# A change to a kernel

A Trainium2 kernel in raw Bass. Each change is traced through the code before it is run; then its result is given, and at the end why.

## The inputs

From the reference program:

~~~python
D_MODEL = 1024
BATCH = 1
SEQ = 256
DEPTH = 2
D_FF = 2816
GDN_HEADS = 8
GDN_DK = 128
GDN_DV = 128
GDN_CONV = 4
CHUNK = 64
CNV_CH = 1024
CNV_K = 31
W_Q = GDN_HEADS * GDN_DK
W_K = GDN_HEADS * GDN_DK
W_V = GDN_HEADS * GDN_DV
W_Z = GDN_HEADS * GDN_DV
W_BETA = GDN_HEADS
W_A = GDN_HEADS
W_GLU = 2 * CNV_CH
W_GATE = 2 * D_MODEL
SPLITS = [int(s) for s in np.cumsum([W_Q + W_K + W_V, W_Z, W_BETA, W_A, W_GLU])]
P_IN = W_Q + W_K + W_V + W_Z + W_BETA + W_A + W_GLU + W_GATE
RMS_EPS = 1e-6
LN_EPS = 1e-5
DEPTH_2 = 4
N_MIXERS = 3
N_GLA = (DEPTH_2 + 2) // 3
N_MLA = (DEPTH_2 + 1) // 3
N_CONV = DEPTH_2 // 3
ALPHA = (2 * DEPTH_2) ** 0.25
BETA = (8 * DEPTH_2) ** -0.25
PLE_DIM = 256
D_FF_2 = 4 * D_MODEL
MAX_OFFSET = 4096
GLA_HEADS = 4
GLA_DK = D_MODEL // 2 // GLA_HEADS
GLA_DV = D_MODEL // GLA_HEADS
GLA_GATE_RANK = 16
GLA_TAU = 16.0
GLA_HK = GLA_HEADS * GLA_DK
GLA_HV = GLA_HEADS * GLA_DV
GLA_IN = 2 * GLA_HK + GLA_HV + D_MODEL + GLA_GATE_RANK
MLA_V = 128
def setup_inputs(seed=0):
    out = dict(first_inputs(seed))
    for name, value in second_inputs(seed + 1).items():
        if name != "x":
            out[name + "_2"] = value
    return out
def setup_inputs(seed=0):
    import zlib
    import numpy as np
    out = dict(_drawn_inputs(seed))
    spreads = {}
    factors = {'ffn1_norm_pre': 3.005,
     'ffn1_norm_post': 4.3,
     'mix_norm_post': 3.378,
     'gdn_norm_w': 4.89,
     'cnv_pw1_b': 4.12,
     'cnv_ln_g': 4.02,
     'cnv_ln_b': 4.433,
     'cnv_b_o': 2.833,
     'ffn2_norm_pre': 5.16,
     'ffn2_norm_post': 7.564,
     'gla_b_gate_2': 8.0,
     'gla_norm_g_2': 8.0,
     'mla_q_norm_2': 8.0,
     'mla_kv_norm_2': 8.0}
    for name, (base, spread) in spreads.items():
        noise = np.random.default_rng([zlib.crc32(name.encode()), seed]).standard_normal(out[name].shape)
        drawn = base * np.exp(spread * noise) if base else spread * noise
        out[name] = __import__('jax').numpy.asarray(drawn.astype(out[name].dtype))
    for name, factor in factors.items():
        out[name] = (out[name] * factor).astype(out[name].dtype)
    return out
~~~

## The kernel

This version passes the check below. Parts that the changes do not touch are left out, as marked.

~~~python
from contextlib import ExitStack
import numpy as np
import concourse.bass as bass
from concourse import mybir
F32 = mybir.dt.float32
F32R = mybir.dt.float32r
I32 = mybir.dt.int32
ALU = mybir.AluOpType
ACT = mybir.ActivationFunctionType
AX = mybir.AxisListType
P = 128
D = 1024
SEQ = 256
NT = SEQ // P
KC = D // P
# ... lines 16 to 18 left out
LAST = 4
W_BASE, W_TOP = 129024, 228864
BANK = 512
# ... lines 22 to 29 left out
LH, LDV = 4, 256
# ... lines 31 to 36 left out
NORM_SCALE = float(GDK) ** -0.5
# ... lines 38 to 70 left out
def unit_list():
# ... lines 72 to 103 left out
    for i, kind in enumerate(KINDS):
# ... lines 105 to 135 left out
        for c in range(FF2_N + 1):
            if c < FF2_N:
                hidden("mlp_w1_2", i, c * BANK, c * BANK + 256)
# ... lines 139 to 155 left out
    slot, before, turn, after = [], [], [], []
# ... lines 157 to 178 left out
def stage_list():
# ... lines 180 to 197 left out
    for i, kind in enumerate(KINDS):
        tag, mlp, ple = f"{kind}.{i}", f"mlp.{i}", f"ple.{i}"
        then = f"{KINDS[i + 1]}.{i + 1}" if i + 1 < L2 else None
        s += [("begin", tag, prev, None), (kind, tag, i // 3), ("project", tag + ".out", 4, mlp), ("ln", tag, r, mlp),
              ("begin", mlp, tag, None), ("ffn", mlp, FF2_N, 4, None), ("ln", mlp, r + 1, ple),
              ("ple_product", ple), ("begin", ple, mlp, None), ("project", ple + ".g", 0, then), ("ple", ple, i, then)]
        prev, r = ple, r + 2
# ... lines 205 to 229 left out
        both = [group(t, g) for g in range(GROUPS)]
# ... lines 231 to 257 left out
    def up(self, name, *keys, by=1):
        sem = self.sem(name)
        self.count[name] += by
        for key in keys:
            self.at[name, key] = self.count[name]
        return sem, by
    def reached(self, name, key):
        return self.sem(name), self.plan[name, key] if self.plan else 1
def emit(nc, io, plan, last=None):
# ... lines 267 to 272 left out
    ctx = ExitStack()
    with ctx:
        sg = Signals(nc, ctx, plan)
        up, when = sg.up, sg.reached
        def sb(name, shape, dt=F32, stack=ctx):
            return stack.enter_context(nc.sbuf_tensor(name, shape, dt))
        sb("first_gap", [P, 96])
        w_raw = sb("w_raw", [P, NS_IN, UW])
        w_hi = sb("w_hi_part", [P, NS_IN, UW], F32R)
# ... lines 282 to 289 stand in the diff
        row = sb("row", [P, 2, 2, D])
        neghalf = sb("neghalf", [P, 16])
        st = sb("stats", [P, 4, 32])
        above = sb("gdn_above", [P, CH])
        sb("stats_gap", [P, 48])
        ident = const[:, C_ID, :]
        ff = ExitStack()
        hid_hi = sb("hid_hi_part", [P, 2, 4, SEQ], F32R, ff)
        hid_lo = sb("hid_lo_part", [P, 2, 4, SEQ], F32R, ff)
        act_out = sb("act_out", [P, 2, NT, BANK], F32, ff)
        hid = sb("hid", [P, 2, NT, BANK], F32, ff)
        ple_g = sb("ple_g", [P, NT, D], F32, ff)
        ple_y = sb("ple_y", [P, NT, D], F32, ff)
        ple_p = sb("ple_p", [P, 2, SEQ], F32, ff)
        ple_hi = sb("ple_hi_part", [P, 2, SEQ], F32R, ff)
        ple_lo = sb("ple_lo_part", [P, 2, SEQ], F32R, ff)
# ... lines 306 to 331 left out
        W1 = [a.rearrange("p (h k) -> p h k", k=GDK) for b in (xn[:, 0, :], xn[:, 1, :], row[:, 0, 1, :], row[:, 1, 1, :])
              for a in (b[:, 0:BANK], b[:, BANK:])]
# ... lines 334 to 362 left out
        S = [lst[:, :, :], ld[:, :, :], tokens_last(la[:, :, :])]
# ... lines 364 to 410 left out
        def hi_of(s):
            return w_hi[:, s, :] if s < NS_IN else wx_hi[:, s - NS_IN, :]
        def lo_of(s):
            return w_lo[:, s, :] if s < NS_IN else wx_lo[:, s - NS_IN, :]
# ... lines 415 to 417 left out
        ps = ctx.enter_context(nc.psum_tensor("ps", [P, 8, BANK], F32))
        def acc(bank, t):
            return ps[:, bank + 2 * t:bank + 2 * t + 2, :].rearrange("p a b -> p (a b)")
        def heads_in(bank):
            return ps[:, bank, :].rearrange("p (h k) -> p h k", k=P)
        def pair(bank):
            return ps[:, bank:bank + 2, :].rearrange("p a (b c) -> p (a b) c", c=P)
        w_in = [sg.sem(f"w_in{n}") for n in range(NS)]
        PREV = {tag: (prev, key) for name, tag, prev, key in (x for x in STAGES if x[0] == "begin")}
        def turned_bank(t, b):
            return ps[:, 4 + 2 * t + b, :].rearrange("p (c s) -> p c s", s=P)
        def y_bank(tag, t, b):
            n = 2 * t + b if tag.startswith(("gla", "mix")) else 2 * (1 - t) + b
            return ps[:, n, :].rearrange("p (c s) -> p c s", s=P)
        def z_bank(t, b):
# ... lines 433 to 440 stand in the diff
        def wide(ap, n):
            return ap.rearrange("p (a b) -> p a b", b=1).to_broadcast([P, ap.shape[1], n])
        def slot_of(h):
            return (h % 2) * (MH // 2) + h // 2
        def over(ap, n):
            return ap.rearrange("p (a b) -> p a b", a=1).to_broadcast([P, n, ap.shape[1]])
        def by_chunk(ap):
            return ap.rearrange("p (a b) -> p a b", b=CH)
# ... lines 449 to 478 left out
        def _(pe):
            used = [0]
            def mm(out, lhsT, rhs_, start=True, stop=True):
                return nc.tensor.matmul(out, lhsT, rhs_, start=start, stop=stop, skip_group_check=True)
# ... lines 483 to 487 left out
            def feature_chunk(s, out, hi, lo, k_n, first=0, ready=None):
                for k in range(k_n):
# ... lines 490 to 492 left out
                    mm(out, hi_of(s)[:, b], hi[:, k, :], k == 0, False)
                    mm(out, hi_of(s)[:, b], lo[:, k, :], False, False)
                    last_ = mm(out, lo_of(s)[:, b], hi[:, k, :], False, k == k_n - 1)
                return last_
            def row_chunk(s, outs, hi, lo, first, start, stop_, width=BANK, n_out=2, tiles=range(NT)):
                for t in tiles:
                    tok = slice(t * P, (t + 1) * P)
                    for n in range(n_out):
                        c = slice(first + n * width, first + (n + 1) * width)
                        mm(outs(t, n), hi[:, tok], hi_of(s)[:, c], start, False)
                        mm(outs(t, n), hi[:, tok], lo_of(s)[:, c], False, False)
                        last_ = mm(outs(t, n), lo[:, tok], hi_of(s)[:, c], False, stop_)
                return last_
            def row_high(s, out, hi, tok, start):
                for n in range(2):
                    c = slice(n * BANK, (n + 1) * BANK)
                    mm(out(n), hi[:, tok], hi_of(s)[:, c], start, False)
                    mm(out(n), hi[:, tok], lo_of(s)[:, c], False, False)
            def row_low(s, out, lo, tok):
                for n in range(2):
                    mm(out(n), lo[:, tok], hi_of(s)[:, n * BANK:(n + 1) * BANK], False, False)
# ... lines 514 to 537 left out
            def begin_at(nxt):
                if nxt is None or nxt.startswith("mix"):
                    return None
                return 2 if nxt.startswith("mlp") else 0
            def last_mm(tag, bank, slot, t, n, hi, lo, end):
                tok, c = slice(t * P, (t + 1) * P), slice(n * BANK, (n + 1) * BANK)
                out = ps[:, bank + 2 * t + n, :]
                mm(out, hi[:, tok], hi_of(slot)[:, c], False, False)
                mm(out, hi[:, tok], lo_of(slot)[:, c], False, False)
                return mm(out, lo[:, tok], hi_of(slot)[:, c], False, end)
            def last_units(tag, bank, parts, nxt):
                slots = []
                for t, n in ((t, n) for t in range(NT) for n in range(2)):
                    end = t == NT - 1 and n == 1
                    for j, (hi, lo, ready) in enumerate(parts):
# ... lines 553 to 560 left out
                        last_ = last_mm(tag, bank, slots[j], t, n, hi, lo, j == LAST - 1)
                        if end:
                            last_.then_inc(*up("w_used", *([("product", tag)] if j == LAST - 1 else [])))
# ... lines 564 to 567 left out
            def project(tag, bank, nxt, source=(h_hi, h_lo), ready=None, more=None):
# ... lines 569 to 573 left out
                out = lambda t, n: ps[:, bank + 2 * t + n, :]
# ... lines 575 to 599 left out
                        row_chunk(slots[k], out, h_hi[:, k, :], h_lo[:, k, :], 0, k == 0, False, tiles=[1]).then_inc(*up("w_used"))
# ... lines 601 to 603 left out
                for k in range(first, KC - LAST):
# ... lines 605 to 609 left out
                last_units(tag, bank, [(source[0][:, k, :], source[1][:, k, :], lo_in(k)) for k in range(KC - LAST, KC)], nxt)
# ... lines 611 to 621 left out
            def ffn(tag, n, blocks, nxt):
                def up_unit(s, c, j, t, high=True, low=True):
                    tok = slice(t * P, (t + 1) * P)
                    out = ps[:, 2 * (c % 2) + t, :]
                    for k in (2 * j, 2 * j + 1):
                        w = slice((k % 2) * BANK, (k % 2 + 1) * BANK)
                        if high:
                            mm(out, h_hi[:, k, tok], hi_of(s)[:, w], k == 0, False)
                            mm(out, h_hi[:, k, tok], lo_of(s)[:, w], False, False)
# ... lines 631 to 641 stand in the diff
                def down_unit(c, blk):
                    pe.wait_ge(*when("hid_lo", (tag, c, blk // 2)))
                    s = next_unit()
                    first = c == 0 and blk == 0
# ... lines 646 to 653 stand in the diff
                        return last_mm(tag, 4, slots_[j], t, m, *part[j], end)
                    pe.wait_ge(*when("hid_lo", (tag, n - 2, 0)))
                    slots_ = [next_unit(), next_unit()]
                    for m in range(2):
                        piece(0, 0, m)
                    piece(1, 0, 0)
                    turn_hidden(n - 1)
                    piece(1, 0, 1)
# ... lines 662 to 664 left out
                    pe.wait_ge(*when("hid_lo", (tag, n - 1, 0)))
# ... lines 666 to 683 left out
                for j in range(4):
# ... lines 685 to 687 left out
                    up_unit(slots[j], 0, j, 0, low=False)
                for j in range(4):
                    if j == 2:
                        begin_tile(tag, 1)
                    if j % 2 == 0:
                        pe.wait_ge(*when("h_lo", (tag, 0, j // 2)))
                    up_unit(slots[j], 0, j, 0, high=False)
                for j in range(4):
                    if j % 2 == 0:
                        pe.wait_ge(*when("h_lo", (tag, 1, j // 2)))
# ... lines 698 to 709 stand in the diff
                            down_unit(c - 1, blk)
                if blocks == 2:
                    gated_end()
                    return
                for blk in range(blocks):
                    down_unit(n - 2, blk)
                last_units(tag, 4, [(hid_hi[:, (n - 1) % 2, blk, :], hid_lo[:, (n - 1) % 2, blk, :], ("hid_lo", (tag, n - 1, blk // 2)))
                                    for blk in range(blocks)], nxt)
# ... lines 718 to 747 left out
                    row_chunk(slots[k], out, h_hi[:, k, :], h_lo[:, k, :], 0, k == 0, False, tiles=[1]).then_inc(*up("w_used"))
# ... lines 749 to 754 left out
            def project16(tag):
# ... lines 756 to 758 left out
                for k in range(KC):
                    c = slice(k * 16, (k + 1) * 16)
                    mm(out, hi_of(s)[:, c], h_hi[:, k, :], k == 0, False)
                    mm(out, hi_of(s)[:, c], h_lo[:, k, :], False, False)
                    last_ = mm(out, lo_of(s)[:, c], h_hi[:, k, :], False, k == KC - 1)
# ... lines 764 to 781 left out
            def heads(bank, f):
                for h in range(GROUP):
                    last_ = f(heads_in(bank)[:, h, :], h)
                return last_
            def side(tag):
                def product(what, half):
                    for k in range(0, KC, 2):
                        s = next_unit()
                        for kk in (k, k + 1):
                            last_ = row_chunk(s, lambda t, n: ps[:, 6 + t, :], h_hi[:, kk, :], h_lo[:, kk, :],
                                              (kk - k) * BANK, kk == 0, kk == KC - 1, BANK, 1)
# ... lines 793 to 817 left out
            def conv_spread(tag):
                pe.wait_ge(*when("root", tag + ".c"))
# ... lines 820 to 822 left out
            def gdn_out(tag, i, r):
# ... lines 824 to 826 left out
                for t in range(NT):
# ... lines 828 to 832 left out
                    for k in range(4):
# ... lines 834 to 838 left out
                        elif k == 3:
# ... lines 840 to 941 left out
            def gla(tag, j):
# ... lines 943 to 978 left out
                def outputs(t):
                    pe.wait_ge(*when("lscore", (tag, len(LEVELS), t)))
                    for h in range(LH):
                        bank, c = 4 + 2 * t + h // 2, slice((h % 2) * LDV, (h % 2 + 1) * LDV)
# ... lines 983 to 1166 left out
            def conv(tag, j):
                def up_unit(s, c, j, t, high=True, low=True):
                    tok = slice(t * P, (t + 1) * P)
                    out = ps[:, 2 * (c % 2) + t, :]
                    for k in (2 * j, 2 * j + 1):
                        w = slice((k % 2) * BANK, (k % 2 + 1) * BANK)
                        if high:
                            mm(out, h_hi[:, k, tok], hi_of(s)[:, w], k == 0, False)
                            mm(out, h_hi[:, k, tok], lo_of(s)[:, w], False, False)
                        if low:
                            last_ = mm(out, h_lo[:, k, tok], hi_of(s)[:, w], False, k == KC - 1)
                    return last_ if low else None
                def turn_cu(c):
                    pe.wait_ge(*when("cu", (tag, c)))
                    for blk in range(2):
                        for t in range(NT):
                            last_ = nc.tensor.transpose(hid_bank(c, 0)[:, blk, t * P:(t + 1) * P],
                                                        cuh[:, c % 2, t, blk * P:(blk + 1) * P], ident)
                    last_.then_inc(*up("cu_turned", (tag, c)))
                slots = []
                for j in range(4):
# ... lines 1188 to 1190 left out
                    up_unit(slots[j], 0, j, 0, low=False)
                for j in range(4):
# ... lines 1193 to 1196 left out
                    up_unit(slots[j], 0, j, 0, high=False)
                for j in range(4):
                    if j % 2 == 0:
                        pe.wait_ge(*when("h_lo", (tag, 1, j // 2)))
                    last_ = up_unit(slots[j], 0, j, 1)
                    last_.then_inc(*up("w_used", *([("up", tag, 0)] if j == 3 else [])))
                for c in range(1, KC // 2):
                    if c >= 2:
                        pe.wait_ge(*when("cu_in", (tag, c - 2)))
                    for j in range(4):
                        s = next_unit()
                        for t in range(NT):
                            last_ = up_unit(s, c, j, t)
# ... lines 1210 to 1219 left out
            def ple_product(tag):
                pe.wait_ge(*when("ple_lo", tag))
                slots = []
                for t in range(NT):
                    for k in range(2):
                        if t == 0:
                            slots.append(next_unit())
                        last_ = row_chunk(slots[k], lambda t, n: ps[:, 2 * t + n, :], ple_hi[:, k, :], ple_lo[:, k, :],
# ... lines 1228 to 1233 left out
            def ple(tag, i, then):
                pass
            def project_(tag, bank, nxt):
# ... lines 1237 to 1240 left out
                project(tag, bank, nxt, (c_hi, c_lo) if tag.endswith("cnv") else (h_hi, h_lo), ready, more)
# ... lines 1242 to 1244 left out
            table = dict(begin=begin, turn=nothing, ffn=ffn, post=post, ln=ln, qkv=qkv, project=project_,
                         project16=project16, z=z, glu=glu_, mixer=mixer, gdn_out=gdn_out, blend=blend,
                         gla=gla, mla=mla, conv=conv, ple=ple, ple_product=ple_product)
# ... lines 1248 to 1251 left out
        def _(act):
            made, pos, owed = [0], [0], [0]
            A = nc.scalar.activation
            def weights(n, most=NU):
                pos[0] += n
                while made[0] < min(NU, most) and AFTER[made[0]] <= pos[0]:
                    u, s = made[0], SLOT[made[0]]
                    made[0] += 1
                    wd = unit_width(UNITS[u])
                    act.wait_ge(w_in[s], 16 * TURN[u])
                    if BEFORE[u] is not None:
                        act.wait_ge(sg.sem("w_used"), BEFORE[u] + 1)
                    scale = unit_norm(u)
                    if scale:
                        A(hi_of(s)[:, 0:BANK], raw_of(s)[:, 0:BANK], ACT.Copy, scale=scale[0])
                        A(hi_of(s)[:, BANK:], raw_of(s)[:, BANK:], ACT.Copy, scale=scale[1]).then_inc(*up("w_hi", u))
                    else:
                        A(hi_of(s)[:, 0:wd], raw_of(s)[:, 0:wd], ACT.Copy).then_inc(*up("w_hi", u))
            def ahead(n, last):
                for k in range(n - LAST if last else n):
                    weights(1)
                owed[0] = LAST if last else 0
            def turn(tag, key=None):
# ... lines 1275 to 1279 left out
                owe(owed[0])
# ... lines 1281 to 1283 left out
            def take_tile(tag, t, b):
# ... lines 1285 to 1290 left out
                for c in range(4 * b, 4 * b + 4):
                    ins = A(h_hi[:, c, tok], turned_bank(t, b)[:, c % 4, :], ACT.Copy, scale=col(key, c))
# ... lines 1293 to 1296 left out
            def square_x(tag, prev, t):
                act.wait_ge(*when("x_new", (prev, t, 1)))
                A(xn[:, t, :], x[:, t, :], ACT.Square,
                  accum_out=st[:, 0, 4 + t:5 + t]).then_inc(*up("sumsq", (tag, t)))
            def owe(n):
                weights(n)
                owed[0] -= n
# ... lines 1304 to 1314 left out
                    weights(0)
            def product_wait(name, t, n=1):
                if t == NT - 1 and n == 1:
                    act.wait_ge(*when("w_used", ("product", name)))
                else:
                    act.wait_ge(*when("product", (name, t, n)))
            def ffn(tag, n, blocks, nxt):
                gated = blocks == 2
# ... lines 1323 to 1329 stand in the diff
                    if c:
# ... lines 1331 to 1349 stand in the diff
                weights(2 * blocks - LAST)
                owed[0] = LAST
            def post(tag, r, factor, then):
                def square_f(t, n):
                    product_wait(tag + ".out" if tag.startswith("mix") else tag, t, n)
                    if t:
                        act.wait_ge(*when("sumsq", (tag + ".p", 0, n)))
                    A(row[:, r % 2, 1, n * BANK:(n + 1) * BANK], ps[:, 4 + 2 * t + n, :], ACT.Square,
                      accum_out=st[:, 0, 2 * t + n:2 * t + n + 1]).then_inc(*up("sumsq", (tag + ".p", t, n)))
# ... lines 1359 to 1378 left out
                owe(owed[0])
            def ln(tag, r, then):
                def square(t):
                    act.wait_ge(*when("less_mean", (tag, t)))
                    A(ple_g[:, t, :], x[:, t, :], ACT.Square, bias=st[:, 3, 8 + t:9 + t],
                      accum_out=st[:, 0, t:t + 1]).then_inc(*up("sumsq", (tag, t)))
                square(0)
                if then.startswith("mlp"):
# ... lines 1387 to 1391 left out
                    owe(owed[0])
# ... lines 1393 to 1395 left out
            def qkv(tag, i):
                act.wait_ge(*when("glu", (tag, KC - 1)))
                for c in range(25):
                    if c < 24:
# ... lines 1400 to 1406 left out
                        A(cacc[:, c % 2, :], src, ACT.Copy, scale=col(("convw", i), c * CONV1 + CONV1 - 1)).then_inc(*up("pre", (tag, c)))
# ... lines 1408 to 1411 left out
                    if c >= 1:
                        act.wait_ge(*when("conv4", (tag, c - 1)))
                        A(qkvT[:, c - 1, :], cacc[:, (c - 1) % 2, :], ACT.Silu).then_inc(*up("silu_qkv", (tag, c - 1)))
            def project(tag, bank, nxt):
# ... lines 1416 to 1420 left out
            def project16(tag):
# ... lines 1422 to 1430 left out
                A(small[:, 6:8, 0:GH], small[:, 4:6, 0:GH], ACT.Exp, scale=-1.0).then_inc(*up("s_step", ("exp", tag)))
                act.wait_ge(*when("s_step", ("exp", tag)))
                A(small[:, 8:10, 0:GH], small[:, 6:8, 0:GH], ACT.Ln, bias=1.0).then_inc(*up("softplus", tag))
            def z(tag):
                weights(KC)
                act.wait_ge(*when("w_used", ("product", tag + ".z")))
                for t in range(NT):
                    A(zs[:, t, :], acc(0, t), ACT.Silu).then_inc(*up("evacuated", (tag + ".z", t)))
# ... lines 1439 to 1447 left out
            def side(tag, i):
                def product(what, half, out):
# ... lines 1450 to 1454 left out
                    A(out[:, :, half * BANK:(half + 1) * BANK], ps[:, 6:8, :], ACT.Copy).then_inc(*up("evacuated", (f"{tag}.{what}", half)))
# ... lines 1456 to 1461 left out
            def gdn_out(tag, i, r):
# ... lines 1463 to 1471 left out
                for n in range(2):
                    act.wait_ge(*when("ln_center", (tag, n)))
                    half = slice(n * KC // 2, (n + 1) * KC // 2)
                    A(hsq[:, half, :], hc[:, half, :], ACT.Square).then_inc(*up("ln_square", (tag, n)))
                weights(KC // 2 - 1)
                for first in (0, KC // 2):
                    act.wait_ge(*when("ln_norm", (tag, first // (KC // 2))))
                    for c in range(first, first + KC // 2):
                        A(hsq[:, c, :], hc[:, c, :], ACT.Silu, bias=col(("lnb", i), c),
                          scale=col(("lng", i), c)).then_inc(*up("cnv_act", (tag, c)))
# ... lines 1482 to 1485 left out
            def group(tag, t, g):
# ... lines 1487 to 1490 left out
                for what, w, b, at in ((1, 6, b1, 4), (0, 3, b2, 0)):
                    act.wait_ge(*when("turned", ("tm", key, what)))
                    for h in range(GROUP):
                        ins = A(W[w][:, h, :], heads_in(b)[:, h, :], ACT.Square, accum_out=sc[:, at + h:at + h + 1])
# ... lines 1495 to 1535 left out
                A(W[4], heads_in(b1), ACT.Copy, scale=-1.0).then_inc(*up("wT_out", key))
# ... lines 1537 to 1554 left out
            def gla(tag, j):
                def chunk(c):
                    act.wait_ge(*when("w_used", ("lqk", tag, c)))
                    out = lqT[:, c, :] if c < 4 else lkT[:, c - 4, :]
                    A(out, ps[:, 4 + c % 2, 0:SEQ], ACT.Copy,
                      scale=NORM_SCALE if c < 4 else 1.0).then_inc(*up("lqk", (tag, c)))
                def decay(n):
# ... lines 1562 to 1565 left out
                    A(to, to, ACT.Exp, scale=-1.0).then_inc(*up("le", (tag, n)))
# ... lines 1567 to 1580 left out
                A(la[:, :, :], la[:, :, :], ACT.Exp, scale=-1.0).then_inc(*up("s_step", ("exp", tag)))
# ... lines 1582 to 1617 left out
                for t in range(NT):
                    act.wait_ge(*when("lo", (tag, t, 0)))
                    for h in range(2):
                        A(LT[:, 2 * t + h, :], acc(4, t)[:, h * LDV:(h + 1) * LDV], ACT.Square,
                          accum_out=st[:, 0, 16 + 4 * t + h:17 + 4 * t + h]).then_inc(*up("out_square", (tag, t)))
# ... lines 1623 to 1625 left out
            def mla(tag, j):
                def square(t):
                    act.wait_ge(*(when("w_used", ("mc", tag)) if t else when("mc_first", tag)))
                    for n in range(2):
                        at = 16 + 2 * t + n
                        A(mqnT[:, 2 * t + n, :], ps[:, 4 + t, n * 256:(n + 1) * 256], ACT.Square,
                          accum_out=st[:, 0, at:at + 1]).then_inc(*up("sumsq", (tag + ".c", t)))
# ... lines 1633 to 1635 left out
                def copied(out, bank, what, n):
                    act.wait_ge(*when("w_used", (f"m{what}n", (tag, n))))
                    for b in range(2):
                        c = 4 * n + 2 * b
                        A(out[:, c:c + 2, :], ps[:, bank + b, :].rearrange("p (c s) -> p c s", s=SEQ), ACT.Copy).then_inc(*up("mT", (tag, what, n)))
# ... lines 1641 to 1680 left out
            def conv(tag, j):
                def take_cu(c):
                    act.wait_ge(*when("cu_turned", (tag, c)))
                    A(cpad[:, 2 * c:2 * c + 2, 2:], hid_bank(c, 0), ACT.Copy).then_inc(*up("cu_in", (tag, c)))
# ... lines 1685 to 1700 left out
            def ple_product(tag):
# ... lines 1702 to 1705 left out
                owe(owed[0])
# ... lines 1707 to 1711 left out
            def ple(tag, i, then):
                def sigmoid(t, n):
                    product_wait(tag + ".g", t, n)
                    A(ple_g[:, t, n * BANK:(n + 1) * BANK], ps[:, 2 * t + n, :], ACT.Sigmoid).then_inc(*up("evacuated", (tag + ".g", t, n)))
# ... lines 1716 to 1722 left out
                if then:
# ... lines 1724 to 1726 left out
                    owe(owed[0])
            table = dict(begin=begin, turn=turn, ffn=ffn, post=post, ln=ln, qkv=qkv, project=project,
                         project16=project16, z=z, glu=glu_, mixer=mixer, gdn_out=gdn_out, blend=nothing,
                         gla=gla, mla=mla, conv=conv, ple=ple, ple_product=ple_product)
# ... lines 1731 to 1734 left out
        def _(dve):
            made, pos, owed, steps, taps = [0], [0], [0], [0], [None]
# ... lines 1737 to 1741 left out
            def weights(n, most=NU):
                pos[0] += n
                while made[0] < min(NU, most) and AFTER[made[0]] <= pos[0]:
                    u, s = made[0], SLOT[made[0]]
                    made[0] += 1
                    wd = unit_width(UNITS[u])
                    dve.wait_ge(*when("w_hi", u))
                    hi = hi_of(s).bitcast(F32)
                    scale = unit_norm(u)
                    if scale:
                        V.scalar_tensor_tensor(lo_of(s)[:, 0:BANK], raw_of(s)[:, 0:BANK], scale[0], hi[:, 0:BANK], ALU.mult, ALU.subtract)
                        V.scalar_tensor_tensor(lo_of(s)[:, BANK:], raw_of(s)[:, BANK:], scale[1], hi[:, BANK:], ALU.mult,
                                               ALU.subtract).then_inc(*up("w_lo", u))
                    else:
                        V.tensor_tensor(lo_of(s)[:, 0:wd], raw_of(s)[:, 0:wd], hi[:, 0:wd], ALU.subtract).then_inc(*up("w_lo", u))
            def ahead(n, last):
                for k in range(n - LAST if last else n):
                    weights(1)
                owed[0] = LAST if last else 0
            def take_z(tag, t, b):
                dve.wait_ge(*when("h_hi", (tag + ".y", t, b)))
                at = (slice(None), slice(4 * b, 4 * b + 4), slice(t * P, (t + 1) * P))
                V.tensor_tensor(h_lo[at], z_bank(t, b), h_hi[at].bitcast(F32), ALU.subtract).then_inc(*up("h_lo", (tag + ".y", t, b)))
            def turn(tag, key=None):
                pass
            def root(tag, n, scale, eps):
                V.tensor_scalar(st[:, 1, 0:n], st[:, 0, 0:n], scale, eps, ALU.mult, ALU.add).then_inc(*up("mean", tag))
                dve.wait_ge(*when("root", tag))
# ... lines 1770 to 1774 left out
            def take_tile(tag, t, b):
# ... lines 1776 to 1778 left out
                if not tag.startswith("mix"):
                    V.tensor_tensor(h_lo[:, 4 * b:4 * b + 4, tok], turned_bank(t, b),
                                    h_hi[:, 4 * b:4 * b + 4, tok].bitcast(F32), ALU.subtract).then_inc(*up("h_lo", (tag, t, b)))
                    return
                for c in range(4 * b, 4 * b + 4):
                    ins = V.scalar_tensor_tensor(h_lo[:, c, tok], turned_bank(t, b)[:, c % 4, :], col(key, c),
                                                 h_hi[:, c, tok].bitcast(F32), ALU.mult, ALU.subtract)
                ins.then_inc(*up("h_lo", (tag, t, b)))
            def take_half(tag, t, b):
                dve.wait_ge(*when("h_hi", (tag, t, b)))
                at = (slice(None), slice(4 * b, 4 * b + 4), slice(t * P, (t + 1) * P))
                V.tensor_tensor(h_lo[at], y_bank(tag, t, b), h_hi[at].bitcast(F32), ALU.subtract).then_inc(*up("h_lo", (tag, t, b)))
            def norm_mean(tag, t):
                dve.wait_ge(*when("sumsq", (tag, t)))
                V.tensor_scalar(st[:, 1, 4 + t:5 + t], st[:, 0, 4 + t:5 + t], 1.0 / D, RMS_EPS, ALU.mult,
                                ALU.add).then_inc(*up("mean", (tag, t)))
            def normed(tag, t):
                dve.wait_ge(*when("root", (tag, t)))
                V.tensor_scalar(xn[:, t, :], x[:, t, :], st[:, 1, 4 + t:5 + t], None,
                                ALU.mult).then_inc(*up("xn", (tag, t)))
            def owe(n):
                weights(n)
                owed[0] -= n
# ... lines 1802 to 1814 left out
                    weights(0, 4)
                    take_tile(tag, 1, 0)
                    take_tile(tag, 1, 1)
                    norm_mean(tag, 1)
                    weights(0)
                    dve.wait_ge(sg.sem("cols_in"), 16)
            def ffn(tag, n, blocks, nxt):
                gated = blocks == 2
                def take_hidden(c):
# ... lines 1824 to 1847 stand in the diff
                weights(2 * blocks - LAST)
                owed[0] = LAST
            def post(tag, r, factor, then):
                weight = row[:, r % 2, 0, :]
                k = 1.0 / D / factor ** 2
                def scaled(t, n):
                    c = slice(n * BANK, (n + 1) * BANK)
                    V.tensor_tensor(xn[:, t, c], ps[:, 4 + 2 * t + n, :], weight[:, c], ALU.mult).then_inc(*up("scaled", (tag, t, n)))
                def first_half(t):
                    dve.wait_ge(*when("sumsq", (tag + ".p", t, 0)))
                    link(V.tensor_scalar(st[:, 3, t:t + 1], st[:, 0, 2 * t:2 * t + 1], k, RMS_EPS / factor ** 2,
                                         ALU.mult, ALU.add))
                    scaled(t, 0)
                def second_half(t):
                    dve.wait_ge(*when("sumsq", (tag + ".p", t, 1)))
                    V.scalar_tensor_tensor(st[:, 1, t:t + 1], st[:, 0, 2 * t + 1:2 * t + 2], k, st[:, 3, t:t + 1],
                                           ALU.mult, ALU.add).then_inc(*up("mean", (tag + ".p", t)))
                    scaled(t, 1)
                def added(t):
                    dve.wait_ge(*when("root", (tag + ".p", t)))
                    dve.wait_ge(*when("scaled", (tag, t, 1)))
                    for n in range(2):
                        c = slice(n * BANK, (n + 1) * BANK)
                        keys = [("row", r), ("end", t)] if n else []
                        V.scalar_tensor_tensor(x[:, t, c], xn[:, t, c], st[:, 1, t:t + 1], x[:, t, c], ALU.mult,
# ... lines 1873 to 1899 left out
                owe(owed[0])
            def ln(tag, r, then):
                def summed(t, n):
                    product_wait(tag if tag.startswith("mlp") else tag + ".out", t, n)
                    c = slice(n * BANK, (n + 1) * BANK)
                    return V.scalar_tensor_tensor(x[:, t, c], x[:, t, c], ALPHA, ps[:, 4 + 2 * t + n, :], ALU.mult, ALU.add,
                                                  accum_out=st[:, 3, 2 * t + n:2 * t + n + 1])
                def centred(t):
                    link(summed(t, 1))
                    less = st[:, 3, 8 + t:9 + t]
                    V.tensor_scalar(less, st[:, 3, 2 * t + 1:2 * t + 2], st[:, 3, 2 * t:2 * t + 1], -1.0 / D,
# ... lines 1911 to 1914 left out
                def variance(t):
                    dve.wait_ge(*when("sumsq", (tag, t)))
                    V.tensor_scalar(st[:, 1, t:t + 1], st[:, 0, t:t + 1], 1.0 / D, LN_EPS, ALU.mult,
                                    ALU.add).then_inc(*up("mean", (tag, t)))
                def finished(t):
                    dve.wait_ge(*when("root", (tag, t)))
                    for n in range(2):
                        c = slice(n * BANK, (n + 1) * BANK)
                        keys = [("row", r), ("end", t)] if n else []
                        V.scalar_tensor_tensor(x[:, t, c], xn[:, t, c], st[:, 1, t:t + 1], row[:, r % 2, 1, c], ALU.mult,
# ... lines 1925 to 1930 left out
                if then.startswith("mlp"):
# ... lines 1932 to 1939 left out
                    owe(owed[0])
# ... lines 1941 to 1946 left out
            def qkv(tag, i):
                link(V.memset(pre[:, :, 0:CONV1 - 1], 0.0))
                for c in range(24):
# ... lines 1950 to 1961 left out
                    if c == 9:
                        dve.wait_ge(*when("sums", tag))
                        link(V.tensor_copy(gate[:, 6:8, 0:32], ps[:, 6, 0:64].rearrange("p (t n) -> p t n", t=NT)))
                        V.tensor_tensor(gate[:, 6:8, 32:40], gate[:, 6:8, 8:16], gate[:, 6:8, 0:8],
                                        ALU.subtract).then_inc(*up("kdiff", tag))
# ... lines 1967 to 1971 left out
            def project(tag, bank, nxt):
# ... lines 1973 to 2038 left out
            def gdn_out(tag, i, r):
                def channels(first):
                    for c in range(first, first + KC // 2):
                        dve.wait_ge(*when("h_hi", (tag + ".c", c)))
                        V.tensor_tensor(c_lo[:, c, :], hsq[:, c, :], c_hi[:, c, :].bitcast(F32),
                                        ALU.subtract).then_inc(*up("h_lo", (tag + ".c", c)))
# ... lines 2045 to 2052 left out
                for n in range(2):
                    half = slice(n * KC // 2, (n + 1) * KC // 2)
                    V.tensor_tensor(hc[:, half, :], hc[:, half, :], over(ps[:, 6, 0:SEQ], KC // 2),
                                    ALU.subtract).then_inc(*up("ln_center", (tag, n)))
# ... lines 2057 to 2087 left out
            def group(tag, t, g, step):
# ... lines 2089 to 2107 left out
                dve.wait_ge(*when("root", ("g", key)))
                TT_(W[1], heads_in(b1), wide(sc[:, 20:24], GDK), ALU.mult).then_inc(*up("kn", key))
                TT_(W[0], heads_in(b2), wide(sc[:, 16:20], GDK), ALU.mult).then_inc(*up("qn", key))
# ... lines 2111 to 2113 left out
                TT_(W[4], W[1], wide(beta, GDK), ALU.mult).then_inc(*up("kb", key))
                dve.wait_ge(*when("qn", key))
                TT_(W[5], W[0], wide(exps[:, hs], GDK), ALU.mult).then_inc(*up("qd", key))
# ... lines 2117 to 2143 left out
                for j in range(2):
# ... lines 2145 to 2158 left out
                    if j:
# ... lines 2160 to 2164 left out
                        dve.wait_ge(*when("root", ("o", key)))
# ... lines 2166 to 2198 left out
            def gla(tag, j):
                def distance(n):
# ... lines 2201 to 2205 left out
                    V.tensor_tensor(o, ref, L, ALU.subtract).then_inc(*up("ld", (tag, n)))
# ... lines 2207 to 2238 left out
                def gated(t):
                    dve.wait_ge(*when("root", ("l", tag, t)))
# ... lines 2241 to 2253 left out
                V.tensor_tensor(la[:, :, :], lb_[:, :, :], la[:, :, :], ALU.subtract).then_inc(*up("la", tag))
# ... lines 2255 to 2308 left out
            def mla(tag, j):
                def mean(t):
                    at = slice(16 + 2 * t, 18 + 2 * t)
                    dve.wait_ge(*when("sumsq", (tag + ".c", t)))
                    V.tensor_scalar(st[:, 1, at], st[:, 0, at], 1.0 / 256, RMS_EPS, ALU.mult, ALU.add).then_inc(*up("mean", (tag + ".c", t)))
                def normed_c(t):
                    dve.wait_ge(*when("root", (tag + ".c", t)))
# ... lines 2316 to 2319 left out
                def take_c(t):
                    dve.wait_ge(*when("h_hi", (tag + ".c", t)))
                    tok = slice(t * P, (t + 1) * P)
                    V.tensor_tensor(mc_lo[:, :, tok], ps[:, t, :].rearrange("p (c s) -> p c s", s=P), mc_hi[:, :, tok].bitcast(F32),
                                    ALU.subtract).then_inc(*up("h_lo", (tag + ".c", t)))
# ... lines 2325 to 2398 left out
            def conv(tag, j):
# ... lines 2400 to 2424 left out
                for c in range(KC):
                    dve.wait_ge(*when("h_hi", (tag + ".y", c)))
                    V.tensor_tensor(h_lo[:, c, :], cz[:, c, :], h_hi[:, c, :].bitcast(F32), ALU.subtract).then_inc(*up("h_lo", (tag + ".y", c)))
# ... lines 2428 to 2434 left out
            def ple(tag, i, then):
                def gated(t, n):
# ... lines 2437 to 2462 left out
        def _(pool):
# ... lines 2464 to 2471 left out
            def root(tag, n, out=None):
# ... lines 2473 to 2475 left out
                nc.gpsimd.tensor_tensor(dst, src, neghalf[:, 0:n], ALU.pow).then_inc(*up("root", tag))
            def begin(tag, prev, key):
# ... lines 2478 to 2483 left out
                if tag.startswith("mlp"):
                    ple = tag.replace("mlp", "ple")
                    pool.dma_start(ple_p[:, :, :], io["p"][int(tag.split(".")[1])]).then_inc(*up("ple_in", ple, by=16))
# ... lines 2487 to 2515 left out
            def gla(tag, j):
                n = int(tag.split(".")[1])
                pool.wait_ge(*when("x_new", (f"ffn2.{L1 - 1}" if n == 0 else f"ple.{n - 1}", 1, 1)))
# ... lines 2519 to 2522 left out
            def mla(tag, j):
                pool.wait_ge(*when("x_new", ("ple.0", 1, 1)))
# ... lines 2525 to 2553 left out
def pack(inputs):
# ... lines 2555 to 2564 left out
    for n, (kind, name, i, a, b, c) in enumerate(units):
        src = f[name][i]
        if kind == "T":
            for m in range(c):
                blocks = src[:b * P, a + m * P:a + (m + 1) * P].reshape(b, P, P)
# ... lines 2570 to 2626 left out
~~~

## The check

Each version is built for the chip and then run in the instruction-level simulator with its race detector on. The run must end, and the outputs must be finite and agree with the reference within bounds. A version can fail by a data race, a semaphore race, a deadlock, NaN or inf, wrong values, a read of memory that it has not written, or a refusal by the build. The simulator fills memory that was never written with NaN and refuses most reads of bytes that still belong to an earlier tile.

## Change 1, to the kernel above

~~~diff
--- before.py
+++ after.py
@@ -282,8 +282,8 @@
         w_lo = sb("w_lo_part", [P, NS_IN, UW], F32R)
         x = sb("x_res", [P, NT, D])
         xn = sb("xn", [P, NT, D])
-        h_hi = sb("h_hi_part", [P, KC, SEQ], F32R)
-        h_lo = sb("h_lo_part", [P, KC, SEQ], F32R)
+        h = sb("h_part", [P, KC, 2, SEQ], F32R)
+        h_hi, h_lo = h[:, :, 0, :], h[:, :, 1, :]
         const = sb("const", [P, N_CONST, P])
         cols = sb("cols", [P, COLS.n])
         sb("cols_gap", [P, 56])
@@ -433,8 +433,14 @@
             return ps[:, 4 + b if t else 3 * b, :].rearrange("p (c s) -> p c s", s=P)
         def gdn_acc(t):
             return ps[:, 0:4:3, :] if t else ps[:, 1:3, :]
+        def h_both(k):
+            return h[:, k, :, :].rearrange("p a s -> p (a s)")
         def hid_bank(c, b):
             return ps[:, 2 * (c % 2) + b, :].rearrange("p (c s) -> p c s", s=SEQ)
+        def first_hid_bank(b):
+            return ps[:, 4 + b, :].rearrange("p (c s) -> p c s", s=SEQ)
+        def by_feature(ap):
+            return ap.rearrange("p t (a s) -> p (t a) s", s=SEQ)
         def col(key, n):
             at = COLS.at[key] + n
             return cols[:, at:at + 1]
@@ -631,11 +637,21 @@
                         if low:
                             last_ = mm(out, h_lo[:, k, tok], hi_of(s)[:, w], False, k == KC - 1)
                     return last_ if low else None
+                def up_wide(s, c, j):
+                    for f in (2, 3, 0, 1):
+                        if c == 1 and j == 0 and f == 0:
+                            pe.wait_ge(*when("relu", (tag, 0)))
+                        for k in (2 * j, 2 * j + 1):
+                            w = slice((k % 2) * BANK + f * P, (k % 2) * BANK + (f + 1) * P)
+                            mm(ps[:, f, :], hi_of(s)[:, w], h_both(k), k == 0, False)
+                            last_ = mm(ps[:, f, SEQ:], lo_of(s)[:, w], h_hi[:, k, :], False, k == KC - 1)
+                    return last_
                 def turn_hidden(c):
                     pe.wait_ge(*when("hid_gated" if blocks == 2 else "hid_square", (tag, c)))
                     for blk in range(blocks):
+                        bank = hid_bank(c, 0) if blocks == 2 else first_hid_bank(blk // 2)
                         for t in range(NT):
-                            last_ = nc.tensor.transpose(hid_bank(c, blk // 2)[:, blk % 2, t * P:(t + 1) * P],
+                            last_ = nc.tensor.transpose(bank[:, blk % 2, t * P:(t + 1) * P],
                                                         hid[:, c % 2, t, blk * P:(blk + 1) * P], ident)
                         if blk % 2:
                             last_.then_inc(*up("hid_turned", (tag, c, blk // 2)))
@@ -646,8 +662,6 @@
                     hi, lo = hid_hi[:, c % 2, blk, :], hid_lo[:, c % 2, blk, :]
                     last_ = row_chunk(s, lambda t, m: ps[:, 4 + 2 * t + m, :], hi, lo, 0, first, False)
                     last_.then_inc(*up("w_used"))
-                    if c == n - 2 and blk == 0:
-                        turn_hidden(n - 1)
                 def gated_end():
                     part = [(hid_hi[:, c % 2, blk, :], hid_lo[:, c % 2, blk, :]) for c in (n - 2, n - 1) for blk in range(2)]
                     def piece(j, t, m, end=False):
@@ -698,12 +712,17 @@
                     last_ = up_unit(slots[j], 0, j, 1)
                     last_.then_inc(*up("w_used", *([("up", tag, 0)] if j == 3 else [])))
                 for c in range(1, n):
+                    if blocks == 4 and c > 1:
+                        pe.wait_ge(*when("up_out", (tag, c - 1)))
                     for j in range(4):
                         s = next_unit()
-                        for t in range(NT):
-                            last_ = up_unit(s, c, j, t)
+                        if blocks == 4:
+                            last_ = up_wide(s, c, j)
+                        else:
+                            for t in range(NT):
+                                last_ = up_unit(s, c, j, t)
                         last_.then_inc(*up("w_used", *([("up", tag, c)] if j == 3 else [])))
-                        if j == 1:
+                        if j == 1 and (blocks == 2 or c == 1):
                             turn_hidden(c - 1)
                     if c < n - 1:
                         for blk in range(blocks):
@@ -1323,7 +1342,34 @@
                 def take_hidden(c):
                     for b in range(blocks // 2):
                         act.wait_ge(*when("hid_turned", (tag, c, b)))
-                        A(hid_hi[:, c % 2, 2 * b:2 * b + 2, :], hid_bank(c, b), ACT.Copy).then_inc(*up("hid_hi", (tag, c, b)))
+                        bank = hid_bank(c, b) if gated else first_hid_bank(b)
+                        A(hid_hi[:, c % 2, 2 * b:2 * b + 2, :], bank, ACT.Copy).then_inc(*up("hid_hi", (tag, c, b)))
+                def wide(c):
+                    s = c % 2
+                    weights(2)
+                    if c == 1:
+                        take_hidden(0)
+                    weights(1)
+                    act.wait_ge(*when("w_used", ("up", tag, c)))
+                    A(by_feature(act_out[:, s]), ps[:, 0:4, SEQ:], ACT.Copy).then_inc(*up("up_low", (tag, c)))
+                    weights(2)
+                    act.wait_ge(*when("hid_square", (tag, c)))
+                    A(hid_hi[:, s], by_feature(hid[:, s]), ACT.Copy).then_inc(*up("hid_hi", (tag, c, 0), (tag, c, 1)))
+                    if c == 2:
+                        ple_tag = tag.replace("mlp", "ple")
+                        act.wait_ge(*when("ple_in", ple_tag))
+                        A(ple_hi[:, :, :], ple_p[:, :, :], ACT.Copy).then_inc(*up("ple_hi", ple_tag))
+                    weights(3)
+                if not gated:
+                    weights(4)
+                    act.wait_ge(*when("w_used", ("up", tag, 0)))
+                    A(act_out[:, 0], ps[:, 0:2, :], ACT.Relu).then_inc(*up("relu", (tag, 0)))
+                    act.wait_ge(*when("relu", (tag, 0)))
+                    A(hid[:, 0], act_out[:, 0], ACT.Square).then_inc(*up("hid_square", (tag, 0)))
+                    for c in range(1, n):
+                        wide(c)
+                    owed[0] = LAST
+                    return
                 for c in range(n):
                     s = c % 2
                     weights(2)
@@ -1331,19 +1377,10 @@
                         take_hidden(c - 1)
                     weights(2)
                     act.wait_ge(*when("w_used", ("up", tag, c)))
-                    if gated:
-                        for t in range(NT):
-                            act.wait_ge(*when("root", (tag, t)))
-                            A(act_out[:, s, t, 0:256], ps[:, 2 * s + t, 0:256], ACT.Silu,
-                              scale=st[:, 1, 4 + t:5 + t]).then_inc(*up("silu", (tag, c, t)))
-                    else:
-                        A(act_out[:, s], ps[:, 2 * s:2 * s + 2, :], ACT.Relu).then_inc(*up("relu", (tag, c)))
-                        act.wait_ge(*when("relu", (tag, c)))
-                        A(hid[:, s], act_out[:, s], ACT.Square).then_inc(*up("hid_square", (tag, c)))
-                        if c == 2:
-                            ple_tag = tag.replace("mlp", "ple")
-                            act.wait_ge(*when("ple_in", ple_tag))
-                            A(ple_hi[:, :, :], ple_p[:, :, :], ACT.Copy).then_inc(*up("ple_hi", ple_tag))
+                    for t in range(NT):
+                        act.wait_ge(*when("root", (tag, t)))
+                        A(act_out[:, s, t, 0:256], ps[:, 2 * s + t, 0:256], ACT.Silu,
+                          scale=st[:, 1, 4 + t:5 + t]).then_inc(*up("silu", (tag, c, t)))
                     if 0 < c < n - 1:
                         weights(blocks)
                 take_hidden(n - 1)
@@ -1824,24 +1861,46 @@
                     for b in range(blocks // 2):
                         dve.wait_ge(*when("hid_hi", (tag, c, b)))
                         hi = hid_hi[:, c % 2, 2 * b:2 * b + 2, :].bitcast(F32)
-                        V.tensor_tensor(hid_lo[:, c % 2, 2 * b:2 * b + 2, :], hid_bank(c, b), hi,
+                        bank = hid_bank(c, b) if gated else first_hid_bank(b)
+                        V.tensor_tensor(hid_lo[:, c % 2, 2 * b:2 * b + 2, :], bank, hi,
                                         ALU.subtract).then_inc(*up("hid_lo", (tag, c, b)))
+                def wide(c):
+                    s = c % 2
+                    weights(2)
+                    if c == 1:
+                        take_hidden(0)
+                    weights(1)
+                    dve.wait_ge(*when("up_low", (tag, c)))
+                    f = by_feature(hid[:, s])
+                    V.tensor_tensor(f, ps[:, 0:4, 0:SEQ], by_feature(act_out[:, s]), ALU.add).then_inc(*up("up_out", (tag, c)))
+                    dve.wait_ge(*when("up_out", (tag, c)))
+                    V.scalar_tensor_tensor(f, f, 0.0, f, ALU.max, ALU.mult).then_inc(*up("hid_square", (tag, c)))
+                    weights(2)
+                    dve.wait_ge(*when("hid_hi", (tag, c, 1)))
+                    V.tensor_tensor(hid_lo[:, s], f, hid_hi[:, s].bitcast(F32),
+                                    ALU.subtract).then_inc(*up("hid_lo", (tag, c, 0), (tag, c, 1)))
+                    if c == 2:
+                        ple_tag = tag.replace("mlp", "ple")
+                        dve.wait_ge(*when("ple_hi", ple_tag))
+                        V.tensor_tensor(ple_lo[:, :, :], ple_p[:, :, :], ple_hi[:, :, :].bitcast(F32),
+                                        ALU.subtract).then_inc(*up("ple_lo", ple_tag))
+                    weights(3)
+                if not gated:
+                    weights(4)
+                    for c in range(1, n):
+                        wide(c)
+                    owed[0] = LAST
+                    return
                 for c in range(n):
                     s = c % 2
                     weights(2)
                     if c:
                         take_hidden(c - 1)
                     weights(2)
-                    if gated:
-                        for t in range(NT):
-                            dve.wait_ge(*when("silu", (tag, c, t)))
-                            V.scalar_tensor_tensor(hid[:, s, t, 0:256], ps[:, 2 * s + t, 256:512], st[:, 1, 4 + t:5 + t],
-                                                   act_out[:, s, t, 0:256], ALU.mult, ALU.mult).then_inc(*up("hid_gated", (tag, c)))
-                    elif c == 2:
-                        ple_tag = tag.replace("mlp", "ple")
-                        dve.wait_ge(*when("ple_hi", ple_tag))
-                        V.tensor_tensor(ple_lo[:, :, :], ple_p[:, :, :], ple_hi[:, :, :].bitcast(F32),
-                                        ALU.subtract).then_inc(*up("ple_lo", ple_tag))
+                    for t in range(NT):
+                        dve.wait_ge(*when("silu", (tag, c, t)))
+                        V.scalar_tensor_tensor(hid[:, s, t, 0:256], ps[:, 2 * s + t, 256:512], st[:, 1, 4 + t:5 + t],
+                                               act_out[:, s, t, 0:256], ALU.mult, ALU.mult).then_inc(*up("hid_gated", (tag, c)))
                     if 0 < c < n - 1:
                         weights(blocks)
                 take_hidden(n - 1)
~~~

### Trace

1. Hunks, in order.
- `h_hi`/`h_lo` become views of one `h` [P, KC, 2, SEQ] F32R; bytes are unchanged.
- `h_both`, `first_hid_bank` (banks 4, 5) and `by_feature` are added.
- PE: `up_wide` writes banks 0 to 3, and `turn_hidden` for `blocks == 4` moves to banks 4, 5.
- `down_unit` loses `turn_hidden(n - 1)`. For `blocks == 4` the PE loop gains an `up_out` wait for c > 1 and turns only c = 0.
- ACT: `take_hidden` bank and `wide(c)`. Semaphores: `up_low`, `hid_square`, `hid_hi` with two keys. The old loop becomes gated only.
- DVE: `wide(c)`. Semaphores: `up_out`, `hid_square`, `hid_lo` with two keys, `ple_lo`.

2. Are the new views legal? For one k, `h[:, k, :, :]` is 2 × 256 adjacent elements, so `p (a s)` is a unit-step run of 512, the moving maximum. The output `ps[:, f, :]` is 512 fp32, one bank. `hid[:, s]` is [P, 2, 512], so `by_feature` gives a dense [P, 4, 256]. Readers of `h_hi[:, k, tok]` only see a larger step per k. These operands close.

3. Is the arithmetic right? At k = 0, `mm(ps[:, f, :], ..., k == 0, False)` clears and fills all of bank f: hi·hi in 0:256, hi·lo in 256:512. `mm(ps[:, f, SEQ:], lo_of, h_hi, False, ...)` then adds where bits are set, since the Trainium skill's PSUM page says a matmul without the first flag accumulates on set bits. Only one group is open per bank. ACT copies the right half and DVE adds it to the left: all three products. `max(f, 0) * f` equals relu squared. `f` is feature by token, the shape that `hid_hi[:, s]` needs. Each DVE instruction has at most one PSUM input. Values hold.

4. Banks 0 to 3 across chunks. Chunk 0 sits in banks 0, 1; chunk 1 starts with f = 2, 3 and, at j = 0, waits `when("relu", (tag, 0))` before f = 0. That is the only reader of chunk 0's sums. For c = 2, PE waits `up_out (tag, 1)`, which DVE raises after reading left halves and after `up_low`, that is, after ACT read the right halves. ACT and DVE reads of a bank are ordered by `dve.wait_ge(*when("up_low", ...))`. Middle trips c = 4 and the last, c = 7, repeat this. Ordered.

5. Banks 4, 5 at c = 1. `turn_hidden(0)` follows matmuls that waited for `h_lo` of both tiles, so `turned_bank` has been read. Afterwards `down_unit(0, 0)` waits `hid_lo (tag, 0, 0)`, then `row_chunk` starts groups in banks 4, 5, 6, 7. Bank 5 still holds blocks 2, 3 for `take_hidden(0)` with b = 1, whose DVE read is signalled by `hid_lo (tag, 0, 1)`. Does anything order that DVE read before PE's write of bank 5? The only candidate is `next_unit`, if it waits on a `w_lo` made by DVE after `take_hidden(0)`. At that point DVE's `pos` within the stage is 4 + 2 = 6, and the down unit is number 8 from zero. `AFTER` and `next_unit` are left out, so this is a possible race that the printed lines do not settle.

6. Weight counts. ACT and DVE each do 4 + 7 × (2 + 1 + 2 + 3) = 60 = 64 − LAST. Before the `up` wait of c = 1, `pos` is 7 of units 0 to 7; at c = 2 it is 15 of 16. The values before the change were 8 and 16. Whether unit 7 is made at 7 rests on the unseen `AFTER`; no fault can be stated.

7. Buffer reuse. `hid_hi[:, 0]` at c = 2 is written after `up` of chunk 2 completes, and PE issued `down_unit(0, ...)` before that; matmuls complete in program order. `act_out[:, s]` at c + 2 follows DVE's earlier `up_out`. `hid[:, 0]` at c = 2 follows PE's transposes of chunk 0. These close.

8. New semaphore use. Which engine raises each name? `up_low`, `relu` and `hid_hi` are raised by ACT; `up_out` and `hid_lo` by DVE. `hid_square` is raised by ACT for c = 0, `...up("hid_square", (tag, 0))`, and by DVE for c = 1 to 7, `...up("hid_square", (tag, c))`. Before the change, ACT raised it alone.

9. What value does a wait on it get? `up` does `self.count[name] += by` and `self.at[name, key] = self.count[name]`; the name carries no engine. `reached` returns `self.plan[name, key]`. Each engine has its own program, `def _(act)` then `def _(dve)`, each with its own `table` of whole stages. Counting therefore follows emission: every ACT increment of the kernel, then every DVE one.
- Four ungated stages exist (`DEPTH_2 = 4`): mlp.0 to mlp.3.
- ACT keys (mlp.0, 0) to (mlp.3, 0) get 1, 2, 3, 4.
- DVE keys (mlp.0, 1) to (mlp.0, 7) get 5 to 11, and so on.

10. Execution in mlp.0. ACT squares chunk 0 and the semaphore is 1. PE's `turn_hidden(0)` waits for 1 and passes. ACT raises `up_low (1)`, DVE adds, raises `up_out (1)` and then `hid_square`, so it reads 2. ACT then runs `act.wait_ge(*when("hid_square", (tag, 1)))`, which asks for 5. DVE's next wait outside `weights` is `hid_hi (tag, 1, 1)`, which ACT raises only after that wait. No further increment can come: ACT's next is in mlp.1, and DVE's next is chunk 2, behind `hid_hi`. PE may go on to chunk 2, then stops at `down_unit(1, 0)` waiting for `hid_lo (tag, 1, 0)`.

11. Could the emission order rescue this? With DVE counted first, (mlp.0, 0) would be 29, and PE's first `turn_hidden` would wait for it with the semaphore at 1. Only emission interleaved stage by stage would fit, and the separate engine functions exclude that. The suspicion stands.

12. Ranking. The unreachable `hid_square` wait in mlp.0, chunk 1, does not depend on timing: ACT waits for 5 with 2 reachable, and DVE waits for ACT. The bank 5 overlap in step 5 lies close by but depends on unseen lines. The forecast is a deadlock, with a data race on bank 5 as the lesser alternative.

Verdict before the run: it deadlocks (chance of passing: 4 in 100).

### Result

The version failed with a data race.

~~~text
PsumBankConflict: PSUM bank conflict (core 0): PE WRITE(ps) and the earlier Activation READ(ps) both use PSUM bank 5, partitions 0-31, and nothing orders them: the earlier instruction is Activation instruction #1511 and engine PE is only synchronized with Activation instructions through #1510.
Prior Instruction I-21082 : ACT Activation wait:S[hid_turned]>=46 out=[dt.float32r@hid_hi_part_set+512:[[2048, 128], [1, 512]]] in=[dt.float32@ps_set+2560:[[4096, 128], [1, 512]], 0, 1, 0] func=ActivationFunctionType.Copy  update:S[hid_hi]++1
Current Instruction I-11452 :  PE Matmult out=[dt.float32@ps_set+2560:[[4096, 128], [1, 512]]] in=[dt.float32r@w_hi_part_set+1536:[[5120, 128], [1, 512]], dt.float32r@hid_hi_part_set:[[2048, 128], [1, 128]]] start_tensor_calc=True stop_tensor_calc=False tile_size=(128, 128) tile_position=(0, 0) 
~~~

## Trying a fix

Step 5 found it: the Matmult at `ps_set+2560` is `down_unit(0, 0)` starting bank 5; Activation #1511 (I-21082, `hid_turned` >= 46) is `take_hidden(0)` with b = 1. PE needs `hid_lo` of b = 1. The `hid_square` numbering of step 9 is mended too.

~~~diff
--- before.py
+++ after.py
@@ -657,5 +657,5 @@
                             last_.then_inc(*up("hid_turned", (tag, c, blk // 2)))
                 def down_unit(c, blk):
-                    pe.wait_ge(*when("hid_lo", (tag, c, blk // 2)))
+                    pe.wait_ge(*when("hid_lo", (tag, c, blocks // 2 - 1)))
                     s = next_unit()
                     first = c == 0 and blk == 0
@@ -1354,5 +1354,5 @@
                     A(by_feature(act_out[:, s]), ps[:, 0:4, SEQ:], ACT.Copy).then_inc(*up("up_low", (tag, c)))
                     weights(2)
-                    act.wait_ge(*when("hid_square", (tag, c)))
+                    act.wait_ge(*when("up_out", ("square", tag, c)))
                     A(hid_hi[:, s], by_feature(hid[:, s]), ACT.Copy).then_inc(*up("hid_hi", (tag, c, 0), (tag, c, 1)))
                     if c == 2:
@@ -1875,5 +1875,5 @@
                     V.tensor_tensor(f, ps[:, 0:4, 0:SEQ], by_feature(act_out[:, s]), ALU.add).then_inc(*up("up_out", (tag, c)))
                     dve.wait_ge(*when("up_out", (tag, c)))
-                    V.scalar_tensor_tensor(f, f, 0.0, f, ALU.max, ALU.mult).then_inc(*up("hid_square", (tag, c)))
+                    V.scalar_tensor_tensor(f, f, 0.0, f, ALU.max, ALU.mult).then_inc(*up("up_out", ("square", tag, c)))
                     weights(2)
                     dve.wait_ge(*when("hid_hi", (tag, c, 1)))
~~~

`hid_lo` of b = 1 follows ACT's and DVE's reads of bank 5, so the first down unit starts after both; neither needs that unit, so no cycle forms. Gated stages keep key 0, and later chunks give both keys one count. With DVE's square counted on `up_out`, ACT alone raises `hid_square`, and no semaphore is added. Left-out waits on the moved keys and the `AFTER` count of step 6 remain risks, judged small. Chance of passing: 82 in 100.

The patched version passed the check.

The pass confirms that PE's wait for the b = 1 key orders the first down unit behind both reads of bank 5, and that the new counts run to the end; the patched version was not run on a chip. This cures the fault. It gives up only the overlap of that unit's bank 4 matmuls with the b = 1 reads. The `down_unit` hunk was not tested alone, so the hang is not proven.

## Why change 1 failed

The rule is an order per bank and quadrant, not per address: a TensorE write there, whether or not it restarts a sum, must be ordered against every read of it by another engine, and here it must come after the reads of the blocks it overwrites. The Trainium skill's PSUM page says that a TensorE write meeting a ScalarE read in one bank and quadrant at the same time raises `PSUM_COLLISION`, so a chip can be harmed too. Before the change `hid_bank` kept these blocks in banks 0 to 3, apart from the down sums.

The trace in hindsight. Step 5 reached the right bank and PE write, but asked only about the DVE read, where the message names the Activation copy before it. It left the matter as "a possible race that the printed lines do not settle", allowing that `next_unit` might order it. No printed wait names `hid_lo (tag, 0, 1)` before `row_chunk`, and the message shows that the left-out lines gave no cover.

Step 12 then ranked a certain hang first. By step 10's own order PE passes `down_unit(0, 0)` before it stops at `down_unit(1, 0)`, and that first unit needs nothing from the blocked `hid_square` wait. The check met the race there, before any hang could be noticed.

The arithmetic of steps 8 to 10 recounts well from the printed lines: (mlp.0, 1) gets 5 while 2 can be reached. No run showed that hang, since the race came first. The patched version does not have it: DVE's square increments are counted on `up_out`, which DVE alone raises, and ACT waits for those.

To carry over. When a change moves a scratch result into PSUM banks that a later accumulation writes, check that the first writer waits for the last reader of every one of those banks. When two faults are found, rank them by the instruction each engine reaches first.
